# A change to a kernel

A Trainium2 kernel in Tile for eight cores. Each change is traced through the code before it is run; then its result is given, and at the end why.

## The inputs

From the reference program:

~~~python
D_MODEL = 1024
BATCH = 1
SEQ = 256
DEPTH = 1
CONV_WIDTH = 512
CONV_KERNEL = 3
N_HEADS = 8
HEAD_DIM = 64
ATTN_WIDTH = N_HEADS * HEAD_DIM
MOBA_BLOCK = 256
MOBA_TOPK = 3
QUERY_CHUNK = 32
N_GROUPS = 4
EXPERTS_PER_GROUP = 8
N_EXPERTS = N_GROUPS * EXPERTS_PER_GROUP
EXPERT_TOPK = 2
D_EXPERT = 256
LN_EPS = 1e-5
IN_COLS = 3 * CONV_WIDTH + 3 * ATTN_WIDTH + 2 * D_MODEL
SPLITS = [CONV_WIDTH, 2 * CONV_WIDTH, 3 * CONV_WIDTH,
          3 * CONV_WIDTH + ATTN_WIDTH, 3 * CONV_WIDTH + 2 * ATTN_WIDTH,
          3 * CONV_WIDTH + 3 * ATTN_WIDTH, 3 * CONV_WIDTH + 3 * ATTN_WIDTH + D_MODEL]
kernel_name = 'hybrid_conv_moba_hmoe'
_drawn_inputs = setup_float32
def setup_float32(seed: int = 0) -> dict:
    key = jax.random.key(0)
    ks = jax.random.split(key, 16)
    beta = (8.0 * DEPTH) ** -0.25
    nrm = lambda k, shape, sc: jax.random.normal(k, shape, jnp.float32) * sc
    ones = lambda n: jnp.ones((n,), jnp.float32)
    col_scale = jnp.concatenate([
        ones(CONV_WIDTH), ones(CONV_WIDTH), beta * ones(CONV_WIDTH),
        ones(ATTN_WIDTH), ones(ATTN_WIDTH), beta * ones(ATTN_WIDTH), ones(2 * D_MODEL)])
    return {
        'x': nrm(ks[0], (BATCH, SEQ, D_MODEL), 1.0),
        'w_in': nrm(ks[1], (DEPTH, D_MODEL, IN_COLS), D_MODEL ** -0.5) * col_scale,
        'conv_w': nrm(ks[2], (DEPTH, CONV_KERNEL, CONV_WIDTH), CONV_KERNEL ** -0.5),
        'w_out_conv': nrm(ks[3], (DEPTH, CONV_WIDTH, D_MODEL), beta * CONV_WIDTH ** -0.5),
        'w_out_attn': nrm(ks[4], (DEPTH, ATTN_WIDTH, D_MODEL), beta * ATTN_WIDTH ** -0.5),
        'w_o': nrm(ks[5], (DEPTH, D_MODEL, D_MODEL), beta * D_MODEL ** -0.5),
        'ln1_g': 1.0 + nrm(ks[6], (DEPTH, D_MODEL), 0.02),
        'ln1_b': nrm(ks[7], (DEPTH, D_MODEL), 0.02),
        'w_router_group': nrm(ks[8], (DEPTH, D_MODEL, N_GROUPS), D_MODEL ** -0.5),
        'w_router_expert': nrm(ks[9], (DEPTH, D_MODEL, N_EXPERTS), D_MODEL ** -0.5),
        'w_gate': nrm(ks[10], (DEPTH, N_EXPERTS, D_MODEL, D_EXPERT), beta * D_MODEL ** -0.5),
        'w_up': nrm(ks[11], (DEPTH, N_EXPERTS, D_MODEL, D_EXPERT), beta * D_MODEL ** -0.5),
        'w_down': nrm(ks[12], (DEPTH, N_EXPERTS, D_EXPERT, D_MODEL), beta * D_EXPERT ** -0.5),
        'ln2_g': 1.0 + nrm(ks[13], (DEPTH, D_MODEL), 0.02),
        'ln2_b': nrm(ks[14], (DEPTH, D_MODEL), 0.02),
    }
def setup_float32(seed=0):
    import zlib
    import numpy as np
    out = dict(_drawn_inputs(seed))
    spreads = {}
    factors = {'ln1_b': 2.755, 'ln2_g': 7.51, 'ln2_b': 7.873, 'ln1_g': 2.675}
    for name, (base, spread) in spreads.items():
        noise = np.random.default_rng([zlib.crc32(name.encode()), seed]).standard_normal(out[name].shape)
        drawn = base * np.exp(spread * noise) if base else spread * noise
        out[name] = __import__('jax').numpy.asarray(drawn.astype(out[name].dtype))
    for name, factor in factors.items():
        out[name] = (out[name] * factor).astype(out[name].dtype)
    return out
def setup_inputs():
    return {k: jnp.asarray(v).astype(jnp.bfloat16) for k, v in setup_float32(0).items()}
~~~

## The kernel

This version passes the check below.

~~~python
from concourse import mybir
import concourse.bass as bass
from concourse.libnrt import PhysicalAddress
from concourse.kernels.custom_comms.operand import get_peer_info
G8 = [list(range(8))]
BF = mybir.dt.bfloat16
F32 = mybir.dt.float32
I32 = mybir.dt.int32
OP = mybir.AluOpType
AF = mybir.ActivationFunctionType
AX = mybir.AxisListType
ET = mybir.EngineType
ALPHA = 2.0 ** 0.25
ALPHA_HI = 1.1875
BIG = 3.0e38
N0, N1, N2, N3, N4, N5, N6 = 1,6,.5,3,1.5,0,3
W1, W2, W3, W4, W5 = 0,0,8,1,2
MC, MS = ((0, 512), (512, 514)), (1, 12)
FC, FS = ((0, 512), (512, 256), (768, 260)), (5, 11, 13)
CAP = 32
SHARD = ("core_a", "core_b", "hbm")
QUARTER = ("core_b", "hbm")
def input_shard_spec():
    return {
        "w_out_conv": (None, None, QUARTER),
        "w_out_attn": (None, None, QUARTER),
        "w_o": (None, QUARTER, None),
        "w_gate": (None, SHARD, None, None),
        "w_up": (None, SHARD, None, None),
        "w_down": (None, SHARD, None, None),
    }
def kernel(tc, ins, outs):
    nc = tc.nc
    with tc.sbuf_pool(name="sb", bufs=1) as sb, tc.psum_pool(name="ps", bufs=5) as pp, tc.psum_pool(name="pw", bufs=1) as pw:
        def T(name, shape, dt=BF):
            return sb.tile(shape, dt, name=name)
        def PS(name, shape, dt=F32):
            return pp.tile(shape, dt, name=name, tag="ps")
        K = Kernel(tc, nc, ins, outs, T, PS)
        K.pwarm = pw.tile([128, 512], F32, name="pwarm")
        K.pz = pw.tile([128, 512], F32, name="pz")
        K.pst = pw.tile([128, 512], F32, name="pst")
        with tc.collective(
            replica_groups=G8,
            shared_outs=[t[:] for t in (K.chs, K.mrecv, K.lrecv, K.x1t, K.mown, K.cown, K.frecv, K.x2t)],
            sems=14,
        ) as cc:
            K.cc = cc
            with tc.manual_schedule(engines={ET.PE, ET.DVE, ET.Activation, ET.Pool, ET.SP}):
                K.run()
class Kernel:
    def __init__(self, tc, nc, ins, outs, T, PS):
        self.tc, self.nc, self.ins, self.outs, self.T, self.PS = tc, nc, ins, outs, T, PS
        self.chs = T("chs", [128, 4, 256])
        self.mrecv = T("mrecv", [128, 2, 1026])
        self.lrecv = T("lrecv", [128, 2, 36], F32)
        self.x1t = T("x1t", [128, 2, 1024])
        self.mown = T("mown", [128, 2, 4])
        self.cown = T("cown", [128, 2, 4], F32)
        self.frecv = T("frecv", [128, 2, 1028])
        self.x2t = T("x2t", [128, 2, 1024])
        self.wgu = T("wgu", [128, 4, 8, 512])
        self.wd = T("wd", [128, 4, 2, 1024])
        self.chunks = []
        for i, nm in enumerate(("w_gate", "w_up")):
            for kh in range(2):
                for e in range(4):
                    self.chunks.append((
                        self.wgu[:, e, kh * 4:kh * 4 + 4, i * 256:(i + 1) * 256],
                        ins[nm][0, e].rearrange("(k p) f -> p k f", p=128)[:, kh * 4:kh * 4 + 4, :],
                    ))
        for q in range(4):
            for e, n in ((0, 2), (2, 2)) if q < 3 else ((0, 2), (2, 1), (3, 1)):
                self.chunks.append((
                    self.wd[:, e:e + n, :, q * 256:(q + 1) * 256],
                    ins["w_down"][0, e:e + n].rearrange("e (k p) f -> p e k f", p=128)[:, :, :, q * 256:(q + 1) * 256],
                ))
    def weights(self, n, gate=None):
        while n > 0 and self.chunks:
            dst, src = self.chunks.pop(0)
            if n < 1:
                m = dst.shape[1] // 2
                self.chunks.insert(0, (dst[:, m:], src[:, m:]))
                dst, src = dst[:, :m], src[:, :m]
            self.after(self.nc.sync.dma_start(out=dst, in_=src), gate)
            n -= 1
    def after(self, ins, gate):
        if gate is not None:
            self.tc.add_manual_dep(ins.ins, gate.ins.name, mybir.DependencyInfo(mybir.DependencyClass.Sync, mybir.DependencyReason.DATA), reason="exchange first")
    def warm(self, n, cols=512):
        for _ in range(n):
            self.nc.tensor.matmul(self.pwarm[:, 0:cols], lhsT=self.zero[:, 0:128], rhs=self.zero[:, 0:cols], start=True, stop=True)
    def evac(self, i, out, in_):
        if i % 2:
            return self.nc.scalar.copy(out=out, in_=in_)
        return self.nc.vector.tensor_copy(out=out, in_=in_)
    def evac_sum(self, i, out, in_, acc):
        with self.nc.allow_low_precision(reason="summed in float32, rounded once"):
            if i % 2:
                return self.nc.scalar.activation(out=out, in_=in_, func=AF.Copy, accum_out=acc)
            return self.nc.vector.tensor_scalar(out=out, in0=in_, scalar1=1.0, scalar2=None, op0=OP.mult, op1=OP.add, accum_out=acc)
    def run(self):
        tc, nc, ins, outs, T, PS, cc = self.tc, self.nc, self.ins, self.outs, self.T, self.PS, self.cc
        V, S, P, PE, SP = nc.vector, nc.scalar, nc.gpsimd, nc.tensor, nc.sync
        mrecv, lrecv, x1t, mown, cown, frecv, x2t = self.mrecv, self.lrecv, self.x1t, self.mown, self.cown, self.frecv, self.x2t
        wgu, wd = self.wgu, self.wd
        x = ins["x"]
        xt = T("xt", [128, 2, 1024])
        for t in range(2):
            SP.dma_start(out=xt[:, t, :], in_=x[0, t * 128:(t + 1) * 128, :])
        pid_s = nc.scalar.partition_id()
        pid_sp = nc.sync.partition_id()
        pid_g = nc.gpsimd.partition_id()
        pid_v = nc.vector.partition_id()
        wqk = T("wqk", [128, 8, 128])
        wv = T("wv", [128, 8, 64])
        wcx = T("wcx", [128, 8, 128])
        wb = T("wb", [128, 8, 64])
        wg = T("wg", [128, 8, 256])
        win = ins["w_in"][0].rearrange("(k p) c -> p k c", p=128)
        def wslice(eng, pid, dst, sec):
            eng.dma_start(out=dst, in_=win[:, :, bass.ds(pid * 64 + 512 * sec, 64)])
        wslice(S, pid_s, wqk[:, :, 0:64], 3)
        wslice(S, pid_s, wqk[:, :, 64:128], 4)
        wslice(SP, pid_sp, wv[:], 5)
        wslice(SP, pid_sp, wcx[:, :, 0:64], 1)
        wslice(SP, pid_sp, wcx[:, :, 64:128], 2)
        wslice(SP, pid_sp, wb[:], 0)
        for i in range(2):
            SP.dma_start(out=wg[:, i * 4:i * 4 + 4, :], in_=win[:, i * 4:i * 4 + 4, bass.ds(pid_sp * 256 + 3072, 256)])
        wout = T("wout", [128, 4, 256])
        for arm in tc.SwitchCoreId([ET.SP], n=256):
            nm = ("w_out_conv", "w_out_attn")[arm.logical % 8 // 4]
            SP.dma_start(out=wout[:], in_=ins[nm][0].rearrange("(q s) c -> q s c", s=4))
        wo = T("wo", [128, 2, 1024])
        for i in range(2):
            SP.dma_start(out=wo[:, i, :], in_=ins["w_o"][0, i * 128:(i + 1) * 128, :])
        self.weights(N0)
        zero = self.zero = T("zero", [128, 512])
        V.memset(zero[:], 0.0)
        ident = T("ident", [128, 128])
        P.affine_select(out=ident[:], in_=zero[:, 0:128], pattern=[[-1, 128]], compare_op=OP.not_equal, fill=1.0, base=0, channel_multiplier=1)
        qa = T("qa", [65, 256])
        ka = T("ka", [65, 256])
        P.iota(ka[64:65, :], pattern=[[1, 256]], base=0, channel_multiplier=0, allow_small_or_imprecise_dtypes=True)
        cmask = T("cmask", [128, 256])
        V.memset(cmask[:, 0:128], 0.0)
        P.affine_select(out=cmask[:, 128:256], in_=zero[:, 0:128], pattern=[[-1, 128]], compare_op=OP.is_ge, fill=-1.0e30, base=0, channel_multiplier=1)
        ip = T("ip", [128, 1], I32)
        P.iota(ip[:], pattern=[[0, 1]], base=0, channel_multiplier=1)
        icol = T("icol", [128, 128], I32)
        P.iota(icol[:], pattern=[[1, 128]], base=0, channel_multiplier=0)
        cw = T("cw", [64, 3])
        P.dma_start(out=cw[:], in_=ins["conv_w"][0].rearrange("k c -> c k")[bass.ds(pid_g * 64, 64), :])
        xo = T("xo", [32, 1024])
        P.dma_start(out=xo[:], in_=x[0].rearrange("(t s a) c -> s t a c", t=2, s=8)[bass.ds(pid_g, 1)])
        wrg = T("wrg", [128, 8, 4])
        wre = T("wre", [128, 8, 32])
        P.dma_start(out=wre[:], in_=ins["w_router_expert"][0].rearrange("(p k) c -> p k c", k=8))
        P.dma_start(out=wrg[:], in_=ins["w_router_group"][0].rearrange("(p k) c -> p k c", k=8))
        gb8 = T("gb8", [128, 2, 8])
        for i, nm in enumerate(("ln1_g", "ln1_b")):
            P.dma_start(out=gb8[:, i, :], in_=ins[nm][0].rearrange("(p k) -> p k", k=8))
        incl = T("incl", [128, 128])
        P.affine_select(out=incl[:], in_=zero[:, 0:128], pattern=[[-1, 128]], compare_op=OP.is_gt, fill=1.0, base=0, channel_multiplier=1)
        iot = T("iot", [128, 32])
        P.iota(iot[:], pattern=[[1, 32]], base=1, channel_multiplier=0, allow_small_or_imprecise_dtypes=True)
        ones = T("ones", [128, 128])
        V.memset(ones[:], 1.0)
        bsel = T("bsel", [4, 128])
        bz = T("bz", [4, 128])
        P.affine_select(out=bz[:], in_=ones[0:4, :], pattern=[[1, 128]], compare_op=OP.is_ge, fill=0.0, base=0, channel_multiplier=-32)
        P.affine_select(out=bsel[:], in_=bz[:], pattern=[[-1, 128]], compare_op=OP.is_ge, fill=0.0, base=31, channel_multiplier=32)
        aI = T("aI", [128, 2, 128])
        for i, c in enumerate((ALPHA_HI, ALPHA - ALPHA_HI)):
            P.affine_select(out=aI[:, i, :], in_=zero[:, 0:128], pattern=[[-1, 128]], compare_op=OP.not_equal, fill=c, base=0, channel_multiplier=1)
        lnv = T("lnv", [4, 4, 256])
        for i, nm in enumerate(("ln1_g", "ln1_b", "ln2_g", "ln2_b")):
            P.dma_start(out=lnv[:, i, :], in_=ins[nm][0].rearrange("(j c) -> j c", j=4))
        slp = T("slp", [65, 8], F32)
        for h in range(8):
            V.memset(slp[64:65, h:h + 1], 2.0 ** -(h + 1))
        V.tensor_scalar(out=qa[64:65, :], in0=ones[64:65, 0:1].to_broadcast([1, 256]), scalar1=slp[64:65, bass.ds(pid_v, 1)], scalar2=None, op0=OP.mult)
        u = T("u", [64, 258])
        V.memset(u[:, 0:2], 0.0)
        self.eps = T("eps", [128, 1], F32)
        V.memset(self.eps[:], 1e-5)
        onem = T("onem", [128, 128], F32)
        V.memset(onem[:], 1.0 / 1024)
        lgt = T("lgt", [32, 44], F32)
        V.memset(lgt[:, 0:8], -BIG)
        self.warm(3)
        xT = T("xT", [128, 8, 256])
        for t in range(2):
            for q in range(2):
                pt = PS(f"pt{t}{q}", [128, 4, 128], BF)
                for k in range(4):
                    PE.transpose(pt[:, k, :], xt[:, t, (4 * q + k) * 128:(4 * q + k + 1) * 128], ident[:])
                self.evac(t == 0 and q == 1, xT[:, 4 * q:4 * q + 4, t * 128:(t + 1) * 128], pt[:])
        p32 = T("p32", [128, 1], I32)
        V.tensor_single_scalar(out=p32[:], in_=ip[:], scalar=31, op=OP.bitwise_and)
        p16 = T("p16", [128, 1], I32)
        V.tensor_single_scalar(out=p16[:], in_=ip[:], scalar=15, op=OP.bitwise_and)
        c32 = T("c32", [128, 128], I32)
        V.tensor_single_scalar(out=c32[:], in_=icol[:], scalar=31, op=OP.bitwise_and)
        p32f = T("p32f", [128, 1], F32)
        V.tensor_copy(out=p32f[:], in_=p32[:])
        gmat = T("gmat", [128, 128], F32)
        V.tensor_scalar(out=gmat[:], in0=c32[:], scalar1=p32f[:], scalar2=1.0 / 1024, op0=OP.is_equal, op1=OP.mult)
        gmatA = T("gmatA", [128, 128], F32)
        P.tensor_single_scalar(out=gmatA[:], in_=gmat[:], scalar=ALPHA, op=OP.mult)
        selp = T("selp", [128, 2], F32)
        sel = T("sel", [128, 2, 32])
        selF = T("selF", [128, 2, 32], F32)
        for t in range(2):
            V.tensor_scalar(out=selp[:, t:t + 1], in0=p16[:], scalar1=16.0 * t, scalar2=None, op0=OP.add)
            V.tensor_scalar(out=selF[:, t, :], in0=icol[:, 0:32], scalar1=selp[:, t:t + 1], scalar2=0.5 / ALPHA, op0=OP.is_equal, op1=OP.mult)
        V.tensor_single_scalar(out=sel[:], in_=selF[:], scalar=ALPHA, op=OP.mult)
        selM = T("selM", [128, 2, 128])
        P.tensor_single_scalar(out=selM[:].rearrange("p t (j r) -> p t j r", j=4), in_=sel[:].unsqueeze(2).to_broadcast([128, 2, 4, 32]), scalar=1.0 / 1024, op=OP.mult)
        pqk = PS("pqk", [128, 256])
        for k in range(8):
            PE.matmul(pqk[:], lhsT=wqk[:, k, :], rhs=xT[:, k, :], start=k == 0, stop=k == 7)
        S.mul(out=qa[0:64, :], in_=pqk[0:64, :], mul=0.125)
        V.tensor_copy(out=ka[0:64, :], in_=pqk[64:128, :])
        pv = PS("pv", [128, 2, 64])
        for t in range(2):
            for k in range(8):
                PE.matmul(pv[:, t, :], lhsT=xT[:, k, t * 128:(t + 1) * 128], rhs=wv[:, k, :], start=k == 0, stop=k == 7)
        dg = T("dg", [64, 3, 64])
        cwf = T("cwf", [64, 3], F32)
        ps0 = PS("ps0", [128, 128])
        PE.matmul(ps0[:], lhsT=qa[:, 0:128], rhs=ka[:, 0:128], start=True, stop=False)
        PE.matmul(ps0[:], lhsT=ident[:], rhs=cmask[:, 128:256], start=False, stop=True)
        ps1 = PS("ps1", [128, 256])
        PE.matmul(ps1[:], lhsT=qa[:, 128:256], rhs=ka[:], start=True, stop=False)
        PE.matmul(ps1[:], lhsT=ident[:], rhs=cmask[:], start=False, stop=True)
        nmx = T("nmx", [128, 2], F32)
        V.tensor_reduce(out=nmx[:, 0:1], in_=ps0[:], axis=AX.X, op=OP.max, negate=True)
        V.tensor_reduce(out=nmx[:, 1:2], in_=ps1[:], axis=AX.X, op=OP.max, negate=True)
        pr = T("pr", [128, 384])
        sm = T("sm", [128, 2], F32)
        vt = T("vt", [128, 2, 64])
        S.copy(out=vt[:], in_=pv[:])
        S.activation(out=pr[:, 0:128], in_=ps0[:], func=AF.Exp, bias=nmx[:, 0:1], scale=1.0, accum_out=sm[:, 0:1])
        S.activation(out=pr[:, 128:384], in_=ps1[:], func=AF.Exp, bias=nmx[:, 1:2], scale=1.0, accum_out=sm[:, 1:2])
        rs = T("rs", [128, 2], F32)
        pn = T("pn", [128, 384])
        V.reciprocal(out=rs[:, 0:1], in_=sm[:, 0:1])
        V.tensor_scalar(out=pn[:, 0:128], in0=pr[:, 0:128], scalar1=rs[:, 0:1], scalar2=None, op0=OP.mult)
        V.reciprocal(out=rs[:, 1:2], in_=sm[:, 1:2])
        V.tensor_scalar(out=pn[:, 128:384], in0=pr[:, 128:384], scalar1=rs[:, 1:2], scalar2=None, op0=OP.mult)
        V.tensor_copy(out=cwf[:], in_=cw[:])
        for k in range(3):
            V.tensor_scalar(out=dg[:, k, :], in0=ident[0:64, 0:64], scalar1=cwf[:, k:k + 1], scalar2=None, op0=OP.mult)
        pcx = PS("pcx", [128, 256])
        for k in range(8):
            PE.matmul(pcx[:], lhsT=wcx[:, k, :], rhs=xT[:, k, :], start=k == 0, stop=k == 7)
        cxs = T("cxs", [64, 256], F32)
        S.copy(out=cxs[:], in_=pcx[64:128, :])
        ppt = PS("ppt", [128, 3, 128], BF)
        pb = PS("pb", [64, 256])
        pT = T("pT", [128, 3, 128])
        ch = T("ch", [64, 8, 256])
        def proj_b(k0):
            for k in range(k0, k0 + 4):
                PE.matmul(pb[:], lhsT=wb[:, k, :], rhs=xT[:, k, :], start=k == 0, stop=k == 7)
        proj_b(0)
        for i in range(3):
            PE.transpose(ppt[:, i, :], pn[:, i * 128:(i + 1) * 128], ident[:])
        V.tensor_copy(out=pT[:], in_=ppt[:])
        V.tensor_tensor(out=u[:, 2:258], in0=pcx[0:64, :], in1=cxs[:], op=OP.mult)
        proj_b(4)
        bs = T("bs", [64, 256], F32)
        S.copy(out=bs[:], in_=pb[:])
        po = PS("po", [64, 256])
        PE.matmul(po[:, 0:128], lhsT=vt[:, 0, :], rhs=pT[:, 0, :], start=True, stop=True)
        PE.matmul(po[:, 128:256], lhsT=vt[:, 0, :], rhs=pT[:, 1, :], start=True, stop=False)
        PE.matmul(po[:, 128:256], lhsT=vt[:, 1, :], rhs=pT[:, 2, :], start=False, stop=True)
        pcv = PS("pcv", [64, 256])
        for k in range(3):
            PE.matmul(pcv[:], lhsT=dg[:, k, :], rhs=u[:, k:k + 256], start=k == 0, stop=k == 2)
        S.copy(out=ch[:, 4:8, :], in_=po[:].unsqueeze(1).to_broadcast([64, 4, 256]))
        V.tensor_tensor(out=ch[:, 0, :], in0=bs[:], in1=pcv[:], op=OP.mult)
        gate = V.tensor_copy(out=ch[:, 1:4, :], in_=ch[:, 0:1, :].to_broadcast([64, 3, 256]))
        n = cc.remote_dma_broadcast_einops(self.chs[:], ch[:], remote_sem=cc.sems[7], rearrange="R (p s) S f -> S (R p) s f", sizes={"S": 8, "p": 16, "s": 4})
        cc.wait_inc(cc.sems[7], n, acquire=[self.chs[:]])
        self.weights(N1, gate)
        th = T("th", [128, 2, 256], F32)
        for i in range(2):
            pg = PS(f"pg{i}", [128, 256])
            for k in range(8):
                PE.matmul(pg[:], lhsT=wg[:, k, i * 128:(i + 1) * 128], rhs=xT[:, k, :], start=k == 0, stop=k == 7)
            S.activation(out=th[:, i, :], in_=pg[:], func=AF.Tanh, scale=0.5)
        S.preload_act_table_set("natural_log_exp_and_others")
        wc = T("wc", [128, 8, 36], F32)
        for c0, c1, w in ((0, 4, wrg), (4, 36, wre)):
            V.scalar_tensor_tensor(out=wc[:, :, c0:c1], in0=w[:], scalar=ALPHA, in1=gb8[:, 0, :].unsqueeze(2).to_broadcast([128, 8, c1 - c0]), op0=OP.mult, op1=OP.mult)
        wcs = T("wcs", [128, 36], F32)
        V.tensor_reduce(out=wcs[:], in_=wc[:].rearrange("p k c -> p c k"), axis=AX.X, op=OP.add)
        wr = T("wr", [128, 8, 36])
        P.tensor_copy(out=wr[:, :, 0:4], in_=wrg[:])
        P.tensor_copy(out=wr[:, :, 4:36], in_=wre[:])
        bT = T("bT", [128, 8, 32])
        P.tensor_copy(out=bT[:], in_=gb8[:, 1, :].unsqueeze(2).to_broadcast([128, 8, 32]))
        pwt = [PS("pwt0", [128, 8, 128], BF)[:], self.pwarm[:].bitcast(BF).rearrange("p (k c) -> p k c", k=8)]
        woT = T("woT", [128, 2, 8, 128])
        for k in range(8):
            PE.transpose(pwt[0][:, k, :], wo[:, 0, k::8], ident[:])
        for i in range(2):
            V.tensor_copy(out=woT[:, 0, 4 * i:4 * i + 4], in_=pwt[0][:, 4 * i:4 * i + 4])
        pxt = self.pz[:, 0:128].bitcast(BF).rearrange("p (k c) -> p k c", k=8)
        for k in range(8):
            PE.transpose(pxt[:, k, :], xo[:, k::8], ident[0:32, 0:32])
        xoT = T("xoT", [128, 8, 32])
        pcm = PS("pcm", [128, 36])
        PE.matmul(pcm[:], lhsT=onem[:], rhs=wcs[:], start=True, stop=True)
        V.tensor_tensor(out=wc[:], in0=wc[:], in1=pcm[:].unsqueeze(1).to_broadcast([128, 8, 36]), op=OP.subtract)
        wc2 = T("wc2", [128, 2, 8, 36])
        yT = T("yT", [128, 2, 256])
        for i in range(2):
            py = PS(f"py{i}", [128, 256])
            for r in range(4):
                PE.matmul(py[:], lhsT=wout[:, r, i * 128:(i + 1) * 128], rhs=self.chs[:, r, :], start=r == 0, stop=r == 3)
            V.scalar_tensor_tensor(out=yT[:, i, :], in0=th[:, i, :], scalar=1.0, in1=py[:], op0=OP.add, op1=OP.mult)
        S.copy(out=wc2[:, 0], in_=wc[:])
        S.copy(out=xoT[:], in_=pxt)
        P.tensor_tensor(out=wc2[:, 1], in0=wc[:], in1=wc2[:, 0], op=OP.subtract)
        for k in range(8):
            PE.transpose(pwt[1][:, k, :], wo[:, 1, k::8], ident[:])
        S.copy(out=woT[:, 1], in_=pwt[1])
        mixs = T("mixs", [128, 2, 1026])
        lps = T("lps", [128, 2, 36], F32)
        nM = [0, 0]
        for h in range(2):
            for t in range(2):
                pm = PS(f"pm{t}{h}", [128, 512])
                for i in range(2):
                    PE.matmul(pm[:], lhsT=yT[:, i, t * 128:(t + 1) * 128], rhs=wo[:, i, h * 512:(h + 1) * 512], start=i == 0, stop=i == 1)
                done = self.evac_sum(t, mixs[:, t, h * 512:(h + 1) * 512], pm[:], mixs[:, t, 1024 + h:1025 + h])
                if t == 0:
                    self.weights((N2, N3)[h], done)
            nM[h] = self.scatter(cc.sems[MS[h]], mrecv, mixs, *MC[h])
        pww = PS("pww", [128, 2, 2, 36])
        for i in range(2):
            for k in range(8):
                PE.matmul(pww[:, i], lhsT=woT[:, i, k, :], rhs=wc2[:, :, k, :], start=k == 0, stop=k == 7)
        wow = T("wow", [128, 2, 2, 36])
        wof = T("wof", [128, 2, 36], F32)
        V.tensor_reduce(out=wof[:], in_=pww[:].rearrange("p i j c -> p i c j"), axis=AX.X, op=OP.add)
        S.copy(out=wow[:, 0], in_=wof[:])
        V.tensor_tensor(out=wow[:, 1], in0=wof[:], in1=wow[:, 0], op=OP.subtract)
        lnb = T("lnb", [128, 4, 256])
        pls = [PS(f"pl{i}", [128, 512]) for i in range(2)]
        PE.matmul(pls[0][:], lhsT=bsel[:], rhs=lnv[:, 0:2, :].rearrange("p a b -> p (a b)"), start=True, stop=True)
        z, pmn = self.pz[:, 0:256], self.pst[:, 8:10]
        for i in range(2):
            for j in range(4):
                PE.matmul(z[32 * j:32 * j + 32, :], lhsT=aI[0:32, i, 0:32], rhs=xo[:, j * 256:(j + 1) * 256], start=i == 0, stop=False, tile_position=(0, 32 * j))
        xs2 = T("xs", [32, 2], F32)
        P.memset(xs2[:], 0.0)
        pxs = self.pst[0:32, 24:25]
        for k in range(8):
            PE.matmul(pxs, lhsT=xoT[:, k, :], rhs=ones[:, 0:1], start=k == 0, stop=k == 7)
        S.copy(out=xs2[:, 0:1], in_=pxs)
        plp = PS("plp", [128, 2, 36])
        for t in range(2):
            for i in range(4):
                PE.matmul(plp[:, t, :], lhsT=yT[:, i % 2, t * 128:(t + 1) * 128], rhs=wow[:, i // 2, i % 2, :], start=i == 0, stop=i == 3)
        gate = S.copy(out=lps[:], in_=plp[:])
        nL = cc.remote_dma_broadcast_einops(lrecv[:], lps[:], remote_sem=cc.sems[8], rearrange="R (S a) t c -> S (R a) t c", sizes={"S": 8, "a": 16})
        self.weights(N4, gate)
        P.memset(x2t[:, :, 0:512], 0.0)
        V.tensor_copy(out=lnb[:, 0:2, :].rearrange("p a b -> p (a b)"), in_=pls[0][:])
        x1 = T("x1", [128, 256])
        PE.matmul(pmn, lhsT=gmatA[0:32, :], rhs=xs2[:], start=True, stop=False)
        self.warm(W2)
        for h in range(2):
            c0, w = MC[h]
            cc.wait_inc(cc.sems[MS[h]], nM[h], acquire=[mrecv[:, :, c0:c0 + w]])
            self.ln_add(z, mrecv, sel, (2 * h, 2 * h + 1))
        for t in range(2):
            PE.matmul(pmn, lhsT=selM[:, t, :], rhs=mrecv[:, t, 1024:1026], start=False, stop=t == 1)
        plg = PS("plg", [32, 36])
        for k in range(8):
            for i in range(2):
                PE.matmul(plg[:], lhsT=xoT[:, k, :], rhs=wc2[:, i, k, :], start=k + i == 0, stop=False)
        rstd, gate = self.ln("1", z, pmn, gmat, lnb[:, 0, :], lnb[:, 1, :], x1)
        PE.matmul(pls[1][:], lhsT=bsel[:], rhs=lnv[:, 2:4, :].rearrange("p a b -> p (a b)"), start=True, stop=True)
        pcb = PS("pcb", [32, 36])
        for k in range(8):
            PE.matmul(pcb[:], lhsT=bT[:, k, :], rhs=wr[:, k, :], start=k == 0, stop=k == 7)
        cst = T("cst", [32, 36], F32)
        S.copy(out=cst[:], in_=pcb[:])
        cc.wait_inc(cc.sems[8], nL, acquire=[lrecv[:]])
        for t in range(2):
            PE.matmul(plg[:], lhsT=selF[:, t, :], rhs=lrecv[:, t, :], start=False, stop=t == 1)
        self.weights(N5, gate)
        n1 = [0, 0]
        for j in range(4):
            n1[j // 2] += cc.remote_dma_broadcast_einops(
                x1t[:, :, j * 256:(j + 1) * 256], x1[32 * j:32 * j + 32, :], remote_sem=cc.sems[2 + 7 * (j // 2)],
                repeat="R (t a) c -> S (R a) t c", sizes={"R": 8, "a": 16})
        gtop = T("gtop", [32, 8], F32)
        etop = T("etop", [32, 8], F32)
        gpen = T("gpen", [32, 4], F32)
        el = T("el", [32, 32], F32)
        msk = T("msk", [32, 32])
        V.scalar_tensor_tensor(out=lgt[:, 8:44], in0=plg[:], scalar=rstd[0:32, :], in1=cst[:], op0=OP.mult, op1=OP.add)
        V.max(out=gtop[:], in_=lgt[:, 0:12])
        V.tensor_scalar(out=gpen[:], in0=lgt[:, 8:12], scalar1=gtop[:, 0:1], scalar2=-1.0e30, op0=OP.is_lt, op1=OP.mult)
        gate = V.tensor_tensor(
            out=el[:].rearrange("p (g e) -> p g e", g=4),
            in0=lgt[:, 12:44].rearrange("p (g e) -> p g e", g=4),
            in1=gpen[:].unsqueeze(2).to_broadcast([32, 4, 8]),
            op=OP.add,
        )
        V.max(out=etop[:], in_=el[:])
        V.tensor_scalar(out=msk[:], in0=el[:], scalar1=etop[:, 1:2], scalar2=None, op0=OP.is_ge)
        n = cc.remote_dma_broadcast_einops(mown[:], msk[:], remote_sem=cc.sems[3], rearrange="R (t a) (S e) -> S (R a) t e", sizes={"R": 8, "S": 8, "a": 16})
        cc.wait_inc(cc.sems[3], n, acquire=[mown[:]])
        self.weights(N6, gate)
        gsh = T("gsh", [32, 4], F32)
        gex = T("gex", [32, 4], F32)
        gsum = T("gsum", [32, 1], F32)
        esh = T("esh", [32, 32], F32)
        eex = T("eex", [32, 32], F32)
        eem = T("eem", [32, 32], F32)
        esum = T("esum", [32, 1], F32)
        comb = T("comb", [32, 32], F32)
        V.tensor_scalar(out=gsh[:], in0=lgt[:, 8:12], scalar1=gtop[:, 0:1], scalar2=None, op0=OP.subtract)
        S.activation(out=gex[:], in_=gsh[:], func=AF.Exp, accum_out=gsum[:])
        V.tensor_scalar(out=esh[:], in0=el[:], scalar1=etop[:, 0:1], scalar2=None, op0=OP.subtract)
        S.activation(out=eex[:], in_=esh[:], func=AF.Exp)
        S.preload_act_table(AF.Tanh)
        V.scalar_tensor_tensor(out=eem[:], in0=msk[:], scalar=1.0, in1=eex[:], op0=OP.mult, op1=OP.mult, accum_out=esum[:])
        V.tensor_tensor(out=esum[:], in0=esum[:], in1=gsum[:], op=OP.mult)
        V.reciprocal(out=esum[:], in_=esum[:])
        gate = V.tensor_scalar(out=comb[:], in0=eem[:], scalar1=esum[:], scalar2=None, op0=OP.mult)
        self.warm(W3)
        ppos = PS("ppos", [128, 2, 4])
        PE.matmul(ppos[:, 0, :], lhsT=incl[:], rhs=mown[:, 0, :], start=True, stop=True)
        PE.matmul(ppos[:, 1, :], lhsT=ones[:], rhs=mown[:, 0, :], start=True, stop=False)
        PE.matmul(ppos[:, 1, :], lhsT=incl[:], rhs=mown[:, 1, :], start=False, stop=True)
        for i in range(2):
            for j in range(4):
                PE.matmul(z[32 * j:32 * j + 32, :], lhsT=aI[:, i, 32 * j:32 * j + 32], rhs=x1[:], start=i == 0, stop=False, tile_position=(0, 32 * j))
        S.copy(out=lnb[:, 2:4, :].rearrange("p a b -> p (a b)"), in_=pls[1][:])
        pmk = T("pmk", [128, 2, 4])
        V.tensor_tensor(out=pmk[:], in0=ppos[:], in1=mown[:], op=OP.mult)
        n = cc.remote_dma_broadcast_einops(cown[:], comb[:], remote_sem=cc.sems[4], rearrange="R (t a) (S e) -> S (R a) t e", sizes={"R": 8, "S": 8, "a": 16})
        cc.wait_inc(cc.sems[4], n, acquire=[cown[:]])
        self.weights(99, gate)
        cnt = T("cnt", [128, 1], F32)
        V.tensor_reduce(out=cnt[:], in_=ppos[:].rearrange("p t e -> p (t e)"), axis=AX.X, op=OP.max)
        over = T("over", [128, 1], I32)
        V.tensor_single_scalar(out=over[:], in_=cnt[:], scalar=CAP + 0.5, op=OP.is_gt)
        s = T("s", [128, 8, 32])
        V.tensor_tensor(
            out=s[:],
            in0=iot[:].unsqueeze(1).to_broadcast([128, 8, 32]),
            in1=pmk[:].rearrange("p t e -> p (t e)").unsqueeze(2).to_broadcast([128, 8, 32]),
            op=OP.is_equal,
        )
        extra = T("extra", [128, 2, 1024])
        P.memset(extra[:], 0.0)
        self.overflow(over, extra, ident, pmk)
        sf = s[:].rearrange("p (t e) s -> p t (e s)", t=2)
        xg = T("xg", [128, 8, 128])
        for q in range(2):
            cc.wait_inc(cc.sems[2 + 7 * q], n1[q], acquire=[x1t[:, :, q * 512:(q + 1) * 512]])
            for i in range(2):
                pgx = PS(f"pgx{q}{i}", [128, 2, 128])
                for k in range(2):
                    kk = q * 4 + 2 * i + k
                    for t in range(2):
                        PE.matmul(pgx[:, k, :], lhsT=x1t[:, t, kk * 128:(kk + 1) * 128], rhs=sf[:, t, :], start=t == 0, stop=t == 1)
                self.evac(i, xg[:, kk - 1:kk + 1, :], pgx[:])
        sw = T("sw", [128, 8, 32])
        V.tensor_tensor(
            out=sw[:], in0=s[:],
            in1=cown[:].rearrange("p t e -> p (t e)").unsqueeze(2).to_broadcast([128, 8, 32]),
            op=OP.mult,
        )
        swf = sw[:].rearrange("p (t e) s -> p t (e s)", t=2)
        pga = PS("pga", [128, 256])
        pup = PS("pup", [128, 256])
        def gate_up(i, p_):
            for k in range(8):
                for e in range(4):
                    PE.matmul(p_[32 * e:32 * e + 32, :], lhsT=xg[:, k, 32 * e:32 * e + 32], rhs=wgu[:, e, k, i * 256:(i + 1) * 256], start=k == 0, stop=k == 7, tile_position=(0, 32 * e))
        gate_up(0, pga)
        self.warm(1)
        gate_up(1, pup)
        pmn = self.pst[:, 16:20]
        xs1 = T("xs1", [128, 4], F32)
        P.memset(xs1[:], 0.0)
        V.tensor_reduce(out=xs1[:, 0:1], in_=x1[:], axis=AX.X, op=OP.add)
        tg = T("tg", [128, 256], F32)
        S.activation(out=tg[:], in_=pga[:], func=AF.Tanh, scale=0.5)
        gg = T("gg", [128, 256], F32)
        V.scalar_tensor_tensor(out=gg[:], in0=tg[:], scalar=1.0, in1=pga[:], op0=OP.add, op1=OP.mult)
        psw = PS("psw", [128, 2, 128], BF)
        for t in range(2):
            PE.transpose(psw[:, t, :], swf[:, t, :], ident[:])
        swT = T("swT", [128, 2, 128])
        S.copy(out=swT[:], in_=psw[:])
        self.warm(1)
        PE.matmul(pmn, lhsT=gmatA[:], rhs=xs1[:], start=True, stop=False)
        hh = T("hh", [128, 256])
        hT = T("hT", [128, 2, 128])
        for f in range(2):
            V.tensor_tensor(out=hh[:, f * 128:(f + 1) * 128], in0=gg[:, f * 128:(f + 1) * 128], in1=pup[:, f * 128:(f + 1) * 128], op=OP.mult)
            ph = PS(f"ph{f}", [128, 128], BF)
            PE.transpose(ph[:], hh[:, f * 128:(f + 1) * 128], ident[:])
            self.evac(1 - f, hT[:, f, :], ph[:])
        yd = T("yd", [128, 1024])
        fsum = T("fsum", [128, 2, 1028])
        nF = []
        pyd = [None] * 4
        def down(q, experts, done=True):
            if pyd[q] is None:
                pyd[q] = PS(f"pyd{q}", [128, 256])
            for f in range(2):
                for e in experts:
                    PE.matmul(pyd[q][32 * e:32 * e + 32, :], lhsT=hT[:, f, 32 * e:32 * e + 32], rhs=wd[:, e, f, q * 256:(q + 1) * 256], start=f == 0, stop=f == 1, tile_position=(0, 32 * e))
            if done:
                r = slice(0, 32 * experts[-1] + 32)
                self.evac(q % 3 + 1, yd[r, q * 256:q * 256 + 256], pyd[q][r, :])
        hs = T("hs", [128, 2, 256])
        def spread():
            phs = PS("phs", [128, 2, 256])
            for f in range(2):
                PE.matmul(phs[:, f, :], lhsT=hh[96:128, f * 128:(f + 1) * 128], rhs=swT[96:128, :, :].rearrange("p t c -> p (t c)"), start=True, stop=True, tile_position=(96, 0))
            S.copy(out=hs[:], in_=phs[:])
        def last():
            for t in range(2):
                for f in range(2):
                    PE.matmul(pfs[3, t], lhsT=hs[:, f, t * 128:(t + 1) * 128], rhs=wd[:, 3, f, 768:1024], start=False, stop=False)
            for t in range(2):
                PE.matmul(pfs[3, t], lhsT=swT[0:96, t, :], rhs=yd[0:96, 768:1024], start=False, stop=True)
                self.evac_sum(t, fsum[:, t, 768:1024], pfs[3, t], fsum[:, t, 1027:1028])
        pfs = {}
        def begin(q, tiles):
            for t in range(2):
                pfs[q, t] = tiles[t]
                PE.matmul(tiles[t], lhsT=ident[:], rhs=extra[:, t, q * 256:(q + 1) * 256], start=True, stop=False)
        def scat(q):
            c = slice(q * 256, (q + 1) * 256)
            for t in range(2):
                PE.matmul(pfs[q, t], lhsT=swT[:, t, :], rhs=yd[:, c], start=False, stop=True)
                self.evac_sum(t, fsum[:, t, c], pfs[q, t], fsum[:, t, 1024 + q:1025 + q])
        spread()
        down(0, range(4))
        down(1, range(4))
        for q in range(2):
            begin(q, [PS(f"pf{q}{t}", [128, 256])[:] for t in range(2)])
            scat(q)
        nF.append(self.scatter(cc.sems[FS[0]], frecv, fsum, *FC[0]))
        down(2, range(4))
        begin(2, [PS(f"pf2{t}", [128, 256])[:] for t in range(2)])
        begin(3, [PS("pf30", [128, 256])[:], self.pwarm[:, 0:256]])
        down(3, (0, 1), done=False)
        down(3, (2,))
        scat(2)
        nF.append(self.scatter(cc.sems[FS[1]], frecv, fsum, *FC[1]))
        last()
        nF.append(self.scatter(cc.sems[FS[2]], frecv, fsum, *FC[2]))
        S.preload_act_table_set("natural_log_exp_and_others")
        self.warm(W5)
        x2 = T("x2", [128, 256])
        for q, js in enumerate(((0, 1), (2,), (3,))):
            c0, w = FC[q]
            cc.wait_inc(cc.sems[FS[q]], nF[q], acquire=[frecv[:, :, c0:c0 + w]])
            self.ln_add(z, frecv, sel, js)
        for t in range(2):
            PE.matmul(pmn, lhsT=selM[:, t, :], rhs=frecv[:, t, 1024:1028], start=False, stop=t == 1)
        self.ln("2", z, pmn, gmat, lnb[:, 2, :], lnb[:, 3, :], x2)
        for arm in tc.SwitchCoreId([ET.Pool], n=256):
            r = arm.logical % 8
            chip = [PhysicalAddress(arm.pa.node_id, arm.pa.rid, i) for i in range(8)]
            to = get_peer_info(arm.pa, next(p for p in chip if p.to_logical() % 8 == 0))
            pieces = [
                ([bass.Src(x2[32 * j + 16 * t:32 * j + 16 * t + 16, :])],
                 [bass.Dst(x2t[16 * r:16 * r + 16, t, j * 256:(j + 1) * 256], rid=to.peer_routing_id, pnc=to.peer_pid, write_sem=cc.sems[6].sem)])
                for t in range(2) for j in range(2)
            ]
            cc.remote_dma_fused([bass.RemoteDMATransfer(dma_engine_mask=to.peer_dma_mask, pieces=pieces)])
            n = 0
            for j in (2, 3):
                n += cc.remote_dma_broadcast_einops(
                    x2t[:, :, j * 256:(j + 1) * 256], x2[32 * j:32 * j + 32, :], remote_sem=cc.sems[10],
                    repeat="R (t a) c -> S (R a) t c", sizes={"R": 8, "a": 16})
            if r == 0:
                cc.wait_inc(cc.sems[6], sum(bin(get_peer_info(p, arm.pa).peer_dma_mask).count("1") for p in chip), acquire=[x2t[:, :, 0:512]])
        cc.wait_inc(cc.sems[10], n, acquire=[x2t[:, :, 512:1024]])
        out = outs[0][0].rearrange("(t p) c -> p t c", t=2)
        for h in range(2):
            c = slice(h * 512, (h + 1) * 512)
            (SP, S)[h].dma_start(out=out[:, :, c], in_=x2t[:, :, c])
    def overflow(self, over, extra, ident, pmk):
        nc, tc, T, bank = self.nc, self.tc, self.T, self.pwarm
        V, S, PE = nc.vector, nc.scalar, nc.tensor
        rv = nc.values_load(over[127:128, 0:1], engines=[ET.PE, ET.DVE, ET.Activation], min_val=0, max_val=1, skip_runtime_bounds_check_because="the result of a comparison is 0 or 1")
        x1T = T("x1T", [128, 8, 256])
        co = T("co", [128, 8], F32)
        ot = T("ot", [128, 256], F32)
        og = T("og", [128, 256], F32)
        oh = T("oh", [128, 256])
        ohT = T("ohT", [128, 4, 2, 256])
        with tc.If(rv > 0):
            V.scalar_tensor_tensor(out=co[:], in0=pmk[:].rearrange("p t e -> p (t e)"), scalar=CAP + 0.5, in1=self.cown[:].rearrange("p t e -> p (t e)"), op0=OP.is_gt, op1=OP.mult)
            for t in range(2):
                for q in range(2):
                    pt = bank[:].bitcast(BF)[:, 0:512].rearrange("p (k c) -> p k c", k=4)
                    for k in range(4):
                        PE.transpose(pt[:, k, :], self.x1t[:, t, (4 * q + k) * 128:(4 * q + k + 1) * 128], ident[:])
                    self.evac(q, x1T[:, 4 * q:4 * q + 4, t * 128:(t + 1) * 128], pt)
            for e in range(4):
                for t in range(2):
                    for k in range(8):
                        PE.matmul(bank[:], lhsT=x1T[:, k, t * 128:(t + 1) * 128], rhs=self.wgu[:, e, k, :], start=k == 0, stop=k == 7)
                    S.activation(out=ot[:], in_=bank[:, 0:256], func=AF.Tanh, scale=0.5)
                    V.scalar_tensor_tensor(out=og[:], in0=ot[:], scalar=1.0, in1=bank[:, 0:256], op0=OP.add, op1=OP.mult)
                    V.scalar_tensor_tensor(out=oh[:], in0=og[:], scalar=co[:, 4 * t + e:4 * t + e + 1], in1=bank[:, 256:512], op0=OP.mult, op1=OP.mult)
                    poh = bank[:].bitcast(BF)[:, 0:256].rearrange("p (f c) -> p f c", f=2)
                    for f in range(2):
                        PE.transpose(poh[:, f, :], oh[:, f * 128:(f + 1) * 128], ident[:])
                    S.copy(out=ohT[:, e, :, t * 128:(t + 1) * 128], in_=poh)
            for t in range(2):
                for h in range(2):
                    for e in range(4):
                        for f in range(2):
                            PE.matmul(bank[:], lhsT=ohT[:, e, f, t * 128:(t + 1) * 128], rhs=self.wd[:, e, f, h * 512:(h + 1) * 512], start=e + f == 0, stop=e + f == 4)
                    self.evac(h, extra[:, t, h * 512:(h + 1) * 512], bank[:])
    def scatter(self, sem, dst, src, c0, w):
        c = slice(c0, c0 + w)
        return self.cc.remote_dma_broadcast_einops(dst[:, :, c], src[:, :, c], remote_sem=sem, rearrange="R (S a) t c -> S (R a) t c", sizes={"S": 8, "a": 16})
    def ln_add(self, z, recv, sel, js):
        for t in range(2):
            for j in js:
                self.nc.tensor.matmul(z[32 * j:32 * j + 32, :], lhsT=sel[:, t, :], rhs=recv[:, t, j * 256:(j + 1) * 256], start=False, stop=t == 1, tile_position=(0, 32 * j))
    def ln(self, tag, z, pmn, gmat, g, b, out):
        nc, T = self.nc, self.T
        V, S, P, PE = nc.vector, nc.scalar, nc.gpsimd, nc.tensor
        nmean = T("nmean" + tag, [128, 1], F32)
        V.tensor_reduce(out=nmean[:], in_=pmn, axis=AX.X, op=OP.add, negate=True)
        m2 = T("m2" + tag, [128, 1], F32)
        V.scalar_tensor_tensor(out=m2[:], in0=nmean[:], scalar=nmean[:], in1=self.eps[:], op0=OP.mult, op1=OP.subtract, reverse1=True)
        sq = T("sq" + tag, [128, 256])
        sqs = T("sqs" + tag, [128, 1], F32)
        S.activation(out=sq[:], in_=z, func=AF.Square, accum_out=sqs[:])
        zc = T("zc" + tag, [128, 256], F32)
        V.scalar_tensor_tensor(out=zc[:], in0=z, scalar=nmean[:], in1=g, op0=OP.add, op1=OP.mult)
        PE.matmul(self.pst[:, 0:1], lhsT=gmat[:], rhs=sqs[:], start=True, stop=True)
        lnv = T("logv" + tag, [128, 1], F32)
        S.activation(out=lnv[:], in_=self.pst[:, 0:1], func=AF.Ln, bias=m2[:], scale=1.0)
        rstd = T("rstd" + tag, [128, 1], F32)
        S.activation(out=rstd[:], in_=lnv[:], func=AF.Exp, scale=-0.5)
        return rstd, V.scalar_tensor_tensor(out=out[:], in0=zc[:], scalar=rstd[:], in1=b, op0=OP.mult, op1=OP.add)
~~~

## The check

Each version is built for the chip and then run in the instruction-level simulator with its race detector on. The run must end, and the outputs must be finite and agree with the reference within bounds. A version can fail by a data race, a semaphore race, a deadlock, NaN or inf, wrong values, a read of memory that it has not written, or a refusal by the build. The simulator fills memory that was never written with NaN and refuses most reads of bytes that still belong to an earlier tile. Tile gives a tile its slot at its first write; tiles of one tag take their slots in the order in which the code first writes them, while other ready work may be reordered; a deadlock over slots is found when the kernel is built.

## Change 1, to the kernel above

~~~diff
--- before.py
+++ after.py
@@ -17,7 +17,7 @@
 W1, W2, W3, W4, W5 = 0,0,8,1,2
 MC, MS = ((0, 512), (512, 514)), (1, 12)
 FC, FS = ((0, 512), (512, 256), (768, 260)), (5, 11, 13)
-CAP = 32
+CAP = 8
 SHARD = ("core_a", "core_b", "hbm")
 QUARTER = ("core_b", "hbm")
 def input_shard_spec():
@@ -165,6 +165,7 @@
         P.affine_select(out=incl[:], in_=zero[:, 0:128], pattern=[[-1, 128]], compare_op=OP.is_gt, fill=1.0, base=0, channel_multiplier=1)
         iot = T("iot", [128, 32])
         P.iota(iot[:], pattern=[[1, 32]], base=1, channel_multiplier=0, allow_small_or_imprecise_dtypes=True)
+        V.memset(iot[:, 8:32], -5.0)
         ones = T("ones", [128, 128])
         V.memset(ones[:], 1.0)
         bsel = T("bsel", [4, 128])
@@ -464,11 +465,12 @@
         )
         extra = T("extra", [128, 2, 1024])
         P.memset(extra[:], 0.0)
+        for q in range(2):
+            cc.wait_inc(cc.sems[2 + 7 * q], n1[q], acquire=[x1t[:, :, q * 512:(q + 1) * 512]])
         self.overflow(over, extra, ident, pmk)
         sf = s[:].rearrange("p (t e) s -> p t (e s)", t=2)
         xg = T("xg", [128, 8, 128])
         for q in range(2):
-            cc.wait_inc(cc.sems[2 + 7 * q], n1[q], acquire=[x1t[:, :, q * 512:(q + 1) * 512]])
             for i in range(2):
                 pgx = PS(f"pgx{q}{i}", [128, 2, 128])
                 for k in range(2):
~~~

### Trace

1. Hunks in order.
   - `CAP = 8` alters the threshold in `over` and in `co`, both 8.5 now.
   - `V.memset(iot[:, 8:32], -5.0)` writes bf16 columns 8..31 of `iot` on the Vector engine, after the Pool `iota`.
   - Two `cc.wait_inc` on `sems[2]` and `sems[9]`, acquiring halves of `x1t`, move ahead of `self.overflow`; they leave the `xg` loop.

2. Slots. `iot` holds 1..8, then -5 in 24 columns. `pmk` is `ppos*mown`: 0 for an unselected token, otherwise a 1-based rank up to 256, exact in bf16. Rank 1 hits column 0, rank 8 column 7, rank 9 nothing; 0 and -5 never meet. So `s` carries ranks 1..8, and columns 8..31 give zero columns in `xg`, hence zero rows in `hh`, `yd` and `swT`. They are written zeros, not unwritten bytes.

3. Does the memset race with the iota? Both write `iot` as one tile, so Tile adds the Pool-to-Vector wait. Could that wait form a cycle? Pool instructions before the iota need `zero`, written earlier by Vector; Pool's first need of `ones` (for `bz`) comes after the iota, and `ones` follows the memset on Vector. There is no cycle.

4. Is the branch taken? `incl` is 1 where p <= c, so partition 127 of `ppos` holds the tile-0 count and the total. 256 tokens times 2 over 32 experts averages 16 per expert, so the maximum of four exceeds 8.5 on practically every core. The `tc.If` body therefore decides the result.

5. Which tokens does it cover? `co = (pmk > 8.5) * cown` takes ranks 9 upward; the slots take 1..8. Each chosen pair is counted exactly once.

6. Body inputs. `x1T` is made from `self.x1t`, all 1024 columns, filled by remote DMA. Previously the waits stood after this read; now q=0 acquires columns 0..511 on `sems[2]` with `n1[0]`, and q=1 columns 512..1023 on `sems[9]` with `n1[1]`. `n1[0]` sums the sends j=0,1 and `n1[1]` j=2,3, matching `2 + 7 * (j // 2)`. Each semaphore is still waited on once. `cown` is acquired before; `wgu` and `wd` are all issued by `weights(99, gate)`.

7. Can the earlier waits hang? Every core sends `x1` before its mask exchange, well ahead of this point, and no send of `x1` depends on anything after the waits. Between old and new places there is no new Pool producer: the body runs on PE, Vector and Scalar. No cross-core cycle arises.

8. Body by hand, e=0, t=0. Eight matmuls write `bank[:]`, 512 fp32 = 2 KiB, one bank, start at k=0. Scalar reads columns 0..255, Vector reads them, then 256..511, one PSUM input per instruction. Transposes then overwrite `bank` as bf16 and are copied to `ohT`. The single tile orders all of it, bank reads against bank reads included. Middle trip e=2, t=1 uses `co[:, 6]`, matching `(t e)`. Final stage: `start=e + f == 0` is true only for the first, `stop=e + f == 4` only for e=3, f=1. Eight matmuls, one group.

9. Scale. Slots: `gg=(tanh+1)*gate`, twice silu, weighted by `swT`. Body: `og` likewise, weighted by `co`. Both are halved later by `sel`, which is 0.5. `ohT` has the f half on partitions, as `wd` does. `extra` is bf16, the same rounding as `yd`.

10. Does `extra` reach every output? `begin(q, ...)` adds `extra` by the identity for q=0..3 with start=True, and `scat` or `last` continues the group with start=False. The Pool memset of `extra` precedes the Vector and Scalar writes in the body, tracked by tile. The shared `pwarm` is written by warm-ups before and after, and by `begin(3)` later: PE writes after Vector and Scalar reads, one tile, ordered.

11. Does any reader of `x1t` lose its wait? The `pgx` matmuls come after both moved waits in program order, on either side of the branch. Tables: Tanh is preloaded, and the body uses only Tanh and Copy.

12. Weighed: the riskiest new access is the body's transposes of `x1t`, now truly executed; the moved `cc.wait_inc(... acquire=[x1t...])` closes it. Ranks are split without gap at 8.5. No fault was found, so the forecast is a pass, the residue being the heavily exercised conditional block.

Verdict before the run: it passes the check (chance of passing: 80 in 100).

### Result

The version passed the check.

## Why change 1 passed

A near version failed with a data race:

~~~text
concourse.bass_interp.WorkerRaceCondition: Worker process crashed during simulation: 2 (exit code 1), 3 (exit code 1), 6 (exit code 1), 7 (exit code 1)
Worker 2 raised bass_rust.RaceCondition: Multi-core race on x1t_106: prior op issued by core 1, current op issued by core 1 (detected on core 1)
READ(x1t_106) without proper synchronization with prior op WRITE(x1t_106) that updates collective_2_88 to 2, but this READ only waited on collective_2_88 >= 0.
[cut]
~~~

From that version to this one:

~~~diff
--- before.py
+++ after.py
@@ -466,9 +466,10 @@
         extra = T("extra", [128, 2, 1024])
         P.memset(extra[:], 0.0)
+        for q in range(2):
+            cc.wait_inc(cc.sems[2 + 7 * q], n1[q], acquire=[x1t[:, :, q * 512:(q + 1) * 512]])
         self.overflow(over, extra, ident, pmk)
         sf = s[:].rearrange("p (t e) s -> p t (e s)", t=2)
         xg = T("xg", [128, 8, 128])
         for q in range(2):
-            cc.wait_inc(cc.sems[2 + 7 * q], n1[q], acquire=[x1t[:, :, q * 512:(q + 1) * 512]])
             for i in range(2):
                 pgx = PS(f"pgx{q}{i}", [128, 2, 128])
~~~

With `CAP = 8` the guarded block inside `with tc.If(rv > 0):` really executes, and its transposes read `self.x1t[:, t, ...]`, bytes that peers push by remote DMA. That is where it could most easily break. As called here, `cc.wait_inc` executes nothing by itself; it makes this core's later reads and writes of the acquired bytes wait for the count, not its earlier ones. So its place in the code decides which readers are covered. Here both declarations, on `cc.sems[2 + 7 * q]`, stand ahead of `self.overflow(over, extra, ident, pmk)`, so the block's transposes and the later `pgx` matmuls all wait.

In the near version the declarations stood after `self.overflow`, inside the `xg` loop. Its message names a READ of `x1t_106` that "only waited on collective_2_88 >= 0", against a WRITE that brings that semaphore to 2. The reader is a transpose of `x1t` in the block: in the printed code no other read of `x1t` stands ahead of the old place of the declaration. The only difference is those moved lines.

Values hold too: `iot` matches ranks 1 to 8, its -5.0 columns match nothing, and `co` takes ranks above 8.5, so every chosen pair is counted once. The passing kernel with `CAP = 32` had the same late declaration; presumably no expert exceeded 32 tokens, so the block was skipped there (no count is printed).

On a chip. No chip run of this version is shown, and a pass in the simulator leaves that open.

The trace in hindsight. The forecast was right. Step 6 decided it, with step 11: the transposes read `self.x1t`, and the declarations now precede them.

Step 7 is loose only in its question, while its facts about the sends and the body's engines hold: "Can the earlier waits hang?" can be read as if they were executing waits, while `cc.wait_inc` as called here itself holds no engine and it is later accesses of `x1t` that wait.



Step 4 rested on an average, 256 times 2 over 32, which is 16; the near version's race bears out that the block runs at least on core 1, the core that the printed message names. The run settles the ranks split, the 0.5 scale and the bank reuse in simulation.

To carry over. When a change makes a guarded block run that was skipped before, check for each buffer filled by remote DMA that its `cc.wait_inc(... acquire=...)` stands in the code before the block's first read, since earlier accesses do not wait.
